# A change to a kernel

A Trainium2 kernel in raw Bass. Each change is traced through the code before it is run; then its result is given, and at the end why.

## The inputs

From the reference program:

~~~python
D_MODEL = 1024
BATCH = 1
SEQ = 512
DEPTH = 2
PLE_DIM = 256
N_EVEN = (DEPTH + 1) // 2
N_ODD = DEPTH // 2
A_WIDTH = D_MODEL // 2
A_GROUPS = 4
A_GROUP_DIM = A_WIDTH // A_GROUPS
A_CHUNK = 128
B_HEADS = 4
B_HEAD_DIM = (D_MODEL // 2) // B_HEADS
B_WIDTH = B_HEADS * B_HEAD_DIM
B_CONV = 4
B_CHUNK = 64
C_HEADS = 8
C_HEAD_DIM = D_MODEL // (2 * C_HEADS)
C_VALUE_DIM = 2 * C_HEAD_DIM
Q_BLOCK = 128
D_FF = 4 * D_MODEL
EVEN_IN = 2 * A_WIDTH + 4 * B_WIDTH + 2 * B_HEADS
NORM_EPS = 1e-6
RES_SCALE = 0.5
CHUNK = 64
CONV_DIM = D_MODEL // 2
CONV_WIDTH = 3
HG_HEADS = 4
HG_DK = 128
HG_DV = (D_MODEL // 2) // HG_HEADS
HG_FDIM = HG_HEADS * HG_DK
HG_WIDTH = HG_HEADS * HG_DV
SB_HEADS = 16
SB_HEAD_DIM = D_MODEL // SB_HEADS
SB_WIDTH = SB_HEADS * SB_HEAD_DIM
D_FF_2 = 4 * D_MODEL
N_EVEN_2 = (DEPTH + 1) // 2
N_ODD_2 = DEPTH // 2
AB_IN = 3 * CONV_DIM + 2 * HG_FDIM + 2 * HG_WIDTH
AB_MIX = CONV_DIM + HG_WIDTH
EPS = 1e-6
_drawn_inputs = setup_inputs
def setup_inputs(seed=0):
    out = dict(first_inputs(seed))
    for name, value in second_inputs(seed + 1).items():
        if name != "x":
            out[name + "_2"] = value
    return out
def setup_inputs(seed=0):
    import zlib
    import numpy as np
    out = dict(_drawn_inputs(seed))
    spreads = {}
    factors = {'gmlp_v_gain': 3.249,
     'attn_q_gain': 2.854,
     'attn_k_gain': 3.046,
     'ln_ple': 4.688,
     'norm_mix_2': 6.713,
     'norm_mlp_2': 46.01,
     'hg_norm_2': 200.0,
     'lb_logits_2': 8.0,
     'q_norm_2': 200.0,
     'k_norm_2': 200.0,
     'w_qkv_2': 8.0,
     'w_out_c_2': 8.0}
    for name, (base, spread) in spreads.items():
        noise = np.random.default_rng([zlib.crc32(name.encode()), seed]).standard_normal(out[name].shape)
        drawn = base * np.exp(spread * noise) if base else spread * noise
        out[name] = __import__('jax').numpy.asarray(drawn.astype(out[name].dtype))
    for name, factor in factors.items():
        out[name] = (out[name] * factor).astype(out[name].dtype)
    return out
~~~

## The kernel

This version passes the check below. Parts that the changes do not touch are left out, as marked.

~~~python
import math
from contextlib import ExitStack
import concourse.bass as bass
from concourse import mybir
F32 = mybir.dt.float32
F32R = mybir.dt.float32r
I32 = mybir.dt.int32
U32 = mybir.dt.uint32
ALU = mybir.AluOpType
ACT = mybir.ActivationFunctionType
AX_X = mybir.AxisListType.X
P = 128
T = 512
NT = T // P
# ... lines 15 to 24 left out
        self.sem, self.names, self.n = sem, list(names), 0
# ... lines 26 to 49 left out
def program(nc: bass.Bass, dram, out, upto="end"):
    rows, col, n_tables = vector_rows()
    ctx = ExitStack()
    with ctx:
        def sb(name, shape, dt=F32):
            return ctx.enter_context(nc.sbuf_tensor(name, shape, dt))
        def sem(name):
            return ctx.enter_context(nc.semaphore(name))
# ... lines 58 to 68 left out
        ident = sb("ident", [P, P])
# ... lines 70 to 72 left out
        upper_s = sb("upper_s", [P, P])
        lower_s = sb("lower_s", [P, P])
        ident_r = sb("ident_r", [P, P], F32R)
        barred = sb("barred", [P, P], F32R)
# ... lines 77 to 87 left out
        pair = [ctx.enter_context(nc.psum_tensor(f"pair{i}", [P, 2, T], F32)) for i in range(3)]
# ... lines 89 to 154 left out
        def take(shape):
            n = int(math.prod(shape))
            a = arena[:, arena_at[0]:arena_at[0] + n]
            arena_at[0] += n
            assert arena_at[0] <= scratch_size, arena_at
            if len(shape) == 2:
                a = a.rearrange("p (a b) -> p a b", b=shape[1])
            if len(shape) == 3:
                a = a.rearrange("p (a b c) -> p a b c", b=shape[1], c=shape[2])
            return a
# ... lines 165 to 361 left out
        def setup_scalar(act):
            setup_loads(act)
            for n in range(8):
                act.wait_ge(x_turned, n + 1)
                nc.scalar.activation(h[:, n, :], ps[2 + n % 2][:, :], ACT.Copy).then_inc(x_copied, 1)
            act.wait_ge(small_load, n_small)
            nc.scalar.activation(neg_exp_a, gates_b[:, 0:4], ACT.Exp).then_inc(acted, 1)
            act.wait_ge(for_act, 1)
            nc.scalar.activation(small[:, 40:42], small[:, 38:40], ACT.Exp).then_inc(acted, 1)
            act.wait_ge(for_act, 2)
            nc.scalar.activation(small[:, 56:68], small[:, 44:56], ACT.Exp).then_inc(acted, 1)
# ... lines 373 to 413 left out
        def ada_finish(v, layer):
            v.wait_ge(ada_turned, 6 * layer + 8)
            at = 48 * layer
            nc.vector.tensor_tensor(mod[:, at:at + 48], ps[6][:, 0:48], vt[:, col["ada_b_2"] + at:col["ada_b_2"] + at + 48],
                                    ALU.add).then_inc(mod_ready, 1)
# ... lines 419 to 423 left out
        def setup_vector(v):
# ... lines 425 to 458 left out
            for i in range(2):
                link(nc.vector.tensor_tensor(lam_in[:, 2 * i, :], lam_in[:, 2 * i, :], lam_in[:, 2 * i + 1, :], ALU.mult))
                link(nc.vector.tensor_reduce(small[:, 38 + i:39 + i], lam_in[:, 2 * i, :], AX_X, ALU.add))
# ... lines 462 to 470 left out
            link(nc.vector.tensor_scalar(lam, small[:, 40:41], small[:, 41:42], LAM_INIT, ALU.subtract, ALU.add))
            link(nc.vector.tensor_scalar(neg_lam, lam, -1.0, None, ALU.mult))
            link(nc.vector.tensor_tensor(small[:, 68:72], small[:, 56:60], small[:, 60:64], ALU.add))
            link(nc.vector.tensor_tensor(small[:, 68:72], small[:, 68:72], small[:, 64:68], ALU.add))
            link(nc.vector.reciprocal(small[:, 72:76], small[:, 68:72]))
            link(nc.vector.tensor_tensor(lb, small[:, 56:60], small[:, 72:76], ALU.mult))
            link(nc.vector.tensor_scalar(one_minus_lb, lb, -1.0, 1.0, ALU.mult, ALU.add))
# ... lines 478 to 489 left out
        X, M = (x_hi, x_lo), (m_hi, m_lo)
# ... lines 491 to 514 left out
        def norm_add(v, i, k):
# ... lines 516 to 518 left out
            nc.vector.tensor_tensor(rb[:, 1, :], rb[:, 1, :], squares(k), ALU.add).then_inc(*norm_dve(f"acc{k}"))
# ... lines 520 to 542 left out
        def norm_root(act, i):
# ... lines 544 to 547 left out
            nc.scalar.activation(rs[:, :], rb[:, 1, :], ACT.Exp, scale=-0.5).then_inc(*norm_act("rstd"))
# ... lines 549 to 561 left out
        def full_low(v, i, k, tiles):
            f = FULL.index(i)
            v.wait_ge(*full_act.at(f, f"hi{k}"))
            nc.vector.scalar_tensor_tensor(out=x_lo[:, k, :], in0=tiles[:, k % 3, :], scalar=norm_gain(i, k)[1],
                                           in1=x_hi[:, k, :].bitcast(F32), op0=ALU.add,
# ... lines 567 to 582 left out
        def gate_col(block2_layer, half, n):
            if block2_layer is None:
                return 1.0
            c = 48 * block2_layer + 24 * half + 16 + n
            return mod[:, c:c + 1]
        def add_chunk(v, q, j, n, gate, wide=False):
            v.wait_ge(*done(q, j))
            bank = ps[j] if wide else ps[j % 2]
            nc.vector.scalar_tensor_tensor(out=h[:, n, :], in0=bank[:, :], scalar=gate, in1=h[:, n, :],
                                           op0=ALU.mult, op1=ALU.add).then_inc(bank_free[j], 1)
        OUTS = ["out_e", "out_o", "out_ab", "out_c"]
        out_done, out_added = sem("out_done"), sem("out_added")
        def out_count(name, half, n):
            return 4 * (2 * OUTS.index(name) + half) + n // 2 + 1
        def in_bank_0(name, half):
            return half == 0 and name in ("out_o", "out_c")
        def half_bank(name, half, n):
            return ps[0] if in_bank_0(name, half) else ps[n % 2]
        def half_part(pe, name, half, n, places, mixed=None):
            q, j = quads[name] + half, n // 2
            bank = half_bank(name, half, n)
            hi, lo = M
            for k in places:
                if k == 0:
                    pe.wait_ge(*ready(q, j))
                if k == 0 and in_bank_0(name, half):
                    pe.wait_ge(*(half_added(name, half, n - 1) if n else freed(q - 1, 3)))
                elif k == 0:
# ... lines 611 to 613 left out
                    if half and n == 0:
                        pe.wait_ge(out_added, out_count(name, 0, 6))
                    if n >= 2 and n % 2 == 0:
                        pe.wait_ge(out_added, out_count(name, half, n - 2))
                    if n >= 2 and n % 2:
                        pe.wait_ge(*freed(q, j - 1))
                if mixed is not None:
                    pe.wait_ge(*mixed(4 * half + k))
                at, x = 2 * k + n % 2, 4 * half + k
# ... lines 623 to 627 left out
        def half_done(name, half, n):
            return done(quads[name] + half, n // 2) if n % 2 else (out_done, out_count(name, half, n))
        def half_added(name, half, n):
            return freed(quads[name] + half, n // 2) if n % 2 else (out_added, out_count(name, half, n))
        def add_half(v, name, half, n, gate):
            v.wait_ge(*half_done(name, half, n))
            nc.vector.scalar_tensor_tensor(out=h[:, n, :], in0=half_bank(name, half, n)[:, :], scalar=gate,
                                           in1=h[:, n, :], op0=ALU.mult, op1=ALU.add
# ... lines 636 to 682 left out
        def mlp_scalar(act, i, norm_before, next_norm):
            mid_hi, _ = mlp_tiles(i)[1]
            if norm_before in RAW_INTO:
                norm_root(act, norm_before)
            for u, q, quarter in mlp_quarters(act, i):
# ... lines 688 to 693 left out
                for n in range(8):
# ... lines 695 to 699 left out
                    nc.scalar.activation(mid_hi[:, n, :], tt[:, n % 3, :], ACT.Copy).then_inc(*mlp_act(f"hi{n}"))
# ... lines 701 to 753 left out
        ple_pe = Steps(sem("ple_pe"), ["p0", "p1"] + [f"proj{n}" for n in range(8)])
        ple_act = Steps(sem("ple_act"), ["p0", "p1"])
        ple_dve = Steps(sem("ple_dve"), [f"mul{n}" for n in range(8)] + ["add"])
# ... lines 757 to 759 left out
        def ple_tensor(pe, i, norm_before):
            q = quads[f"ple{i}"]
            def turned_p():
                pe.wait_ge(ple_load, 32 * i + 32)
                pe.wait_ge(*freed(q - 1, 3))
                for k in range(2):
                    for b in range(NT):
                        last = nc.tensor.transpose(ps[3 + k][:, b * P:(b + 1) * P], p_in[:, b, k * P:(k + 1) * P], ident[:, :])
                    last.then_inc(*ple_pe(f"p{k}"))
                norm_tensor(pe, norm_before)
            for n in range(8):
# ... lines 771 to 774 left out
                if n < 2:
                    pe.wait_ge(*ple_act.at(i, "p1"))
# ... lines 777 to 782 left out
        def ple_scalar(act, i, norm_before, next_norm):
            for k in range(2):
                act.wait_ge(*ple_pe.at(i, f"p{k}"))
                nc.scalar.activation(p_t[:, k, :], ps[3 + k][:, :], ACT.Copy).then_inc(*ple_act(f"p{k}"))
# ... lines 787 to 798 left out
        def ple_vector(v, i, norm_before, next_norm):
# ... lines 800 to 808 left out
            for n in range(8):
# ... lines 810 to 818 left out
                nc.vector.tensor_tensor(h[:, n, :], h[:, n, :], tt[:, n % 3, :], ALU.add).then_inc(ple_add, 1)
# ... lines 820 to 825 left out
        ple_dve.names.remove("add")
        ple_add = sem("ple_add")
        def rsqrt(act, steps, unit, name, src, dst, tmp, scale):
            nc.scalar.activation(tmp, src, ACT.Ln, scale=scale, bias=eps_col).then_inc(*steps(f"{name}_ln"))
            act.wait_ge(*steps.at(unit, f"{name}_ln"))
            nc.scalar.activation(dst, tmp, ACT.Exp, scale=-0.5).then_inc(*steps(f"{name}_rs"))
# ... lines 832 to 841 left out
        def gmlp_tensor(pe):
# ... lines 843 to 851 left out
            for g in range(4):
# ... lines 853 to 860 left out
                for b in range(NT):
                    last = nc.tensor.transpose(ps[4][:, b * P:(b + 1) * P], gm_xc[:, b * P:(b + 1) * P], ident[:, :])
# ... lines 863 to 870 left out
        def gmlp_scalar(act):
# ... lines 872 to 880 left out
            for g in range(4):
# ... lines 882 to 886 left out
                nc.scalar.activation(gm_nat.rearrange("p b t -> p (b t)"), ps[4][:, :], ACT.Copy).then_inc(*gmlp_act("nat"))
# ... lines 888 to 890 left out
                nc.scalar.activation(m_hi[:, g, :], tt[:, 0, :], ACT.Copy).then_inc(*gmlp_act("hi"))
        def gmlp_vector(v):
            for g in range(4):
# ... lines 894 to 896 left out
                nc.vector.scalar_tensor_tensor(out=gm_xc, in0=ps[2][:, :], scalar=-1.0 / P, in1=gm_v, op0=ALU.mult,
                                               op1=ALU.add).then_inc(*gmlp_dve("xc"))
# ... lines 899 to 903 left out
                nc.vector.scalar_tensor_tensor(out=blocks(gm_s), in0=blocks(ps[5][:, :]), scalar=vt[:, c:c + 1],
                                               in1=over_blocks(gmlp_bs[:, g, :]), op0=ALU.mult,
                                               op1=ALU.add).then_inc(*gmlp_dve("s"))
# ... lines 907 to 920 left out
        def gates_turn(pe):
            pe.wait_ge(*gates_act.at(0, "raw"))
            for b in range(NT):
                last = nc.tensor.transpose(ps[5][:, b * 8:b * 8 + 8], ga_raw[0:8, b * P:(b + 1) * P], ident[0:8, 0:8])
# ... lines 925 to 929 left out
        def gates_scalar(act):
            act.wait_ge(*gates_pe.at(0, "logits"))
            nc.scalar.activation(ga_raw[0:8, :], ps[6][0:8, :], ACT.Copy).then_inc(*gates_act("raw"))
# ... lines 933 to 939 left out
            nc.scalar.activation(ga_e, ga_e, ACT.Exp, scale=-1.0).then_inc(*gates_act("exp"))
            act.wait_ge(*gates_act.at(0, "exp"))
            nc.scalar.activation(ga_e, ga_e, ACT.Ln, bias=1.0).then_inc(*gates_act("ln"))
        def gates_first(v):
            v.wait_ge(*gates_pe.at(0, "turn"))
            logits = ps[5][:, 0:32].rearrange("p (b e) -> p b e", e=8)
            nc.vector.tensor_tensor(ga_x, logits[:, :, 4:8], gates_b[:, 4:8].unsqueeze(1).to_broadcast([P, NT, 4]),
                                    ALU.add).then_inc(*gates_dve("x"))
            nc.vector.tensor_copy(small[:, 37:38], ones[:, 0:1]).then_inc(*gates_dve("copy"))
        def gates_rest(v):
            v.wait_ge(*gates_act.at(0, "ln"))
            nc.vector.scalar_tensor_tensor(out=ga_x, in0=ga_x, scalar=0.0, in1=ga_e, op0=ALU.max,
                                           op1=ALU.add).then_inc(*gates_dve("sp"))
            v.wait_ge(*gates_dve.at(0, "sp"))
            nc.vector.tensor_tensor(g_nat[:, :, :], ga_x, neg_exp_a.unsqueeze(1).to_broadcast([P, NT, 4]),
# ... lines 955 to 982 left out
        delta_act = Steps(sem("delta_act"), ["kb", "kd", "vb"]
# ... lines 984 to 996 left out
        def delta_tensor(pe):
# ... lines 998 to 1027 left out
            for u in range(4):
# ... lines 1029 to 1040 left out
                def turned(bank, src, step):
                    for b in range(NT):
                        s = slice(b * P, (b + 1) * P)
                        last = nc.tensor.transpose(ps[bank][:, s], src[:, s], ident[:, :])
# ... lines 1045 to 1101 left out
        def delta_scalar(act):
            def decays_first(u):
                act.wait_ge(*dfront_pe.at(u, "rows_g"))
                nc.scalar.activation(dl_eg, ps[2][:, :], ACT.Exp).then_inc(*dfront_act("eg"))
                act.wait_ge(*dfront_dve.at(u, "gc_col"))
                nc.scalar.activation(egcol, gccol, ACT.Exp).then_inc(*dfront_act("egc"))
            def decays_rest(u):
                act.wait_ge(*dfront_dve.at(u, "dt_arg"))
                nc.scalar.activation(dl_dt, dl_dt, ACT.Exp).then_inc(*dfront_act("dt"))
                act.wait_ge(*dfront_dve.at(u, "kd_arg"))
                nc.scalar.activation(kdcol, kdcol, ACT.Exp).then_inc(*dfront_act("kd_col"))
# ... lines 1113 to 1126 left out
            def z_raw(u):
                act.wait_ge(*done(quads["delta"] + u, 3))
                nc.scalar.activation(dl_z, ps[1][:, :], ACT.Copy).then_inc(bank_free[3], 1)
# ... lines 1130 to 1132 left out
            def o_high(u):
                act.wait_ge(*delta_out_dve.at(u, "o_g"))
                nc.scalar.activation(m_hi[:, 4 + u, :], tt[:, 0, :], ACT.Copy).then_inc(*delta_out_act("o_hi"))
# ... lines 1136 to 1146 left out
            for u in range(4):
                def scaled(dst, src, cols, step):
                    for b in range(NT):
                        s = slice(b * P, (b + 1) * P)
                        last = nc.scalar.activation(dst[:, s], src[:, s], ACT.Copy, scale=cols[:, b:b + 1])
                    last.then_inc(*delta_act(step))
                def taken(dst, bank, step, n=T):
                    act.wait_ge(*delta_pe.at(u, {"y": "turn"}.get(step[0], step[0]) + step[1:]))
                    nc.scalar.activation(dst, ps[bank][:, 0:n], ACT.Copy).then_inc(*delta_act(step))
                act.wait_ge(*delta_pe.at(u, "k_turn"))
                act.wait_ge(*dfront_dve.at(u, "be"))
                scaled(dl_kb, ps[6], becol, "kb")
# ... lines 1159 to 1196 left out
                nc.scalar.activation(dl_o, ps[2][:, :], ACT.Copy).then_inc(*delta_out_act("o_raw"))
# ... lines 1198 to 1201 left out
        def delta_vector(v):
# ... lines 1203 to 1206 left out
            def conv(u, i, steps=range(4)):
                x, buf = (("q", dl_q), ("k", dl_k), ("v", dl_v))[i]
                src = ps[i % 2]
                for n in steps:
# ... lines 1211 to 1215 left out
                    else:
                        v.wait_ge(*dconv_dve.at(u, f"{x}_tap{n - 1}"))
                        ins = nc.vector.scalar_tensor_tensor(out=buf[:, n:T], in0=src[:, 0:T - n], scalar=t,
                                                             in1=buf[:, n:T], op0=ALU.mult, op1=ALU.add)
# ... lines 1220 to 1225 left out
            def columns(u):
# ... lines 1227 to 1234 left out
                for b in range(NT):
                    last = nc.vector.tensor_scalar(dl_bdiag[:, b, :], ident[:, :], bcol[:, b:b + 1], -1.0, ALU.mult, ALU.mult)
# ... lines 1237 to 1284 left out
            for u in range(4):
# ... lines 1286 to 1293 left out
                nc.vector.tensor_copy(blocks(dl_x), over_blocks(ident[:, :])).then_inc(*delta_dve("x_i"))
                nc.vector.tensor_copy(blocks(dl_y), over_blocks(ident[:, :])).then_inc(*delta_dve("y_i"))
# ... lines 1296 to 1317 left out
                for l in range(1, LEVELS):
# ... lines 1319 to 1324 left out
                    nc.vector.tensor_tensor(left(dl_x, n), left(dl_x, n), packed(ps[4][:, 0:T // 2], n), ALU.add
# ... lines 1326 to 1347 left out
                for b in range(3):
# ... lines 1349 to 1352 left out
                    else:
                        v.wait_ge(*delta_pe.at(u, f"o{b}"))
                        nc.vector.scalar_tensor_tensor(out=dl_s, in0=dl_s, scalar=decay[:, b:b + 1],
                                                       in1=ps[5][:, s], op0=ALU.mult, op1=ALU.add
# ... lines 1357 to 1373 left out
        class Front:
            def __init__(self, name, out, q, k, v, nat):
                self.out, self.raw = out, name == "attn"
                self.quad, self.q, self.k, self.v, self.nat = name, q, k, v, nat
                self.q_summed, self.k_summed, self.v_turned = (sem(f"{name}_{x}") for x in ("q_sum", "k_sum", "v_turn"))
                self.q_rooted = Steps(sem(f"{name}_q_root"), ["sq", "q_ln", "q_rs"])
                self.k_rooted = Steps(sem(f"{name}_k_root"), ["sq", "k_ln", "k_rs"])
                self.v_nat, self.q_n, self.k_n = (sem(f"{name}_{x}") for x in ("v_nat", "q_n", "k_n"))
# ... lines 1382 to 1403 left out
            def parts(self, pe, u, i, half):
                if (u, i) in OUT_BESIDE:
                    for n, ks in OUT_BESIDE[u, i][half]:
                        half_part(pe, self.out, 0, n, ks)
                    return
                if (u, i) == (6, 1):
                    return self.part(pe, "v", 7, range(4 * half, 4 * half + 4))
                x, w, ks = ((("v", u, range(0, 4)), ("v", u, range(4, 8))),
                            (("q", u + 2, range(0, 3)), ("q", u + 2, range(3, 6))),
                            (("q", u + 2, range(6, 8)), ("k", u + 2, range(0, 3))),
                            (("k", u + 2, range(3, 6)), ("k", u + 2, range(6, 8))))[i][half]
# ... lines 1415 to 1433 left out
            def v_turn(self, pe, w, bank_read):
# ... lines 1435 to 1440 left out
                for b in range(NT):
                    last = nc.tensor.transpose(ps[1][:, b * P:(b + 1) * P], v[:, b * P:(b + 1) * P], ident[:, :])
                last.then_inc(self.v_turned, 1)
            def taken(self, act, x, w, buf):
# ... lines 1445 to 1447 left out
                nc.scalar.activation(buf, bank[:, :], ACT.Copy).then_inc(bank_free[j % 4], 1)
# ... lines 1449 to 1472 left out
            def v_natural(self, act, w):
                act.wait_ge(self.v_turned, w + 1)
                nc.scalar.activation(self.nat, ps[1][:, :], ACT.Copy).then_inc(self.v_nat, 1)
# ... lines 1476 to 1483 left out
        N_ITEMS = 8 * NT
# ... lines 1485 to 1488 left out
        def rising(g):
            u, b = divmod(g, NT)
            return u, b, b, (b + 1) * P
# ... lines 1492 to 1508 stand in the diff
        def at_col(g, what):
            c = 8 * (g % 4) + 2 * ("max", "sum", "inv", "lam").index(what)
            return at_small[:, c:c + 2]
        def at_bank(u):
            return ps[1] if u < 7 else ps[7]
        def attn_constants():
            for c in range(NT):
                last = nc.vector.tensor_scalar(at_bias[:, c * P:(c + 1) * P], idx[:, :], -1.0, float(384 - c * P),
                                               ALU.mult, ALU.add)
            last.then_inc(bias_made, 1)
            nc.vector.wait_ge(bias_made, 1)
            nc.vector.tensor_scalar(at_o, at_bias, 0.0, BIG, ALU.is_lt, ALU.mult).then_inc(bias_made, 1)
            nc.vector.wait_ge(bias_made, 2)
            nc.vector.tensor_tensor(at_bias, at_bias, at_o, ALU.add).then_inc(bias_made, 1)
            nc.vector.wait_ge(bias_made, 3)
            nc.vector.tensor_scalar(at_dist, at_bias, -1.0, None, ALU.mult).then_inc(bias_made, 1)
        def attn_tensor(pe):
            f = at_front
            def scores(g):
                if g >= N_ITEMS:
                    return
                u, i, b, n = item(g)
# ... lines 1531 to 1545 stand in the diff
                pe.wait_ge(f.v_nat, u + 1)
                if u + 2 < 8:
                    pe.wait_ge(*f.q_rooted.at(u + 2, "q_ln"))
                for kb in range(NT):
                    last = nc.tensor.matmul(at_bank(u)[:, kb * P:T], at_nat[:, kb * P:(kb + 1) * P], at_w[:, kb, kb * P:T],
                                            start=(kb == 0), stop=(kb == NT - 1), skip_group_check=True)
# ... lines 1552 to 1563 left out
            f.q_sum(pe, 1, ps[1])
            for g in range(N_ITEMS):
                u, i, b, n = item(g)
                f.parts(pe, u, i, 0)
# ... lines 1568 to 1574 stand in the diff
                f.parts(pe, u, i, 1)
                if i == 3:
                    values(u)
                scores(g + 3)
# ... lines 1579 to 1585 left out
        def attn_scalar(act):
            f = at_front
            def exps(g):
                if g >= N_ITEMS:
                    return
# ... lines 1591 to 1597 stand in the diff
                act.wait_ge(at_pv, u + 1)
                nc.scalar.activation(at_o, at_bank(u)[:, :], ACT.Copy).then_inc(*at_mix("o_raw"))
                act.wait_ge(*at_mix.at(u, "o_raw"))
                nc.scalar.activation(at_sq, at_o, ACT.Square).then_inc(*at_mix("o_sq"))
# ... lines 1602 to 1604 left out
            def o_high(u):
                act.wait_ge(at_o_t, u + 1)
                nc.scalar.activation(m_hi[:, u, :], tt[:, 0, :], ACT.Copy).then_inc(at_o_hi, 1)
# ... lines 1608 to 1624 left out
            for g in range(N_ITEMS):
# ... lines 1626 to 1638 left out
                act.wait_ge(at_turn, g + 1)
                nc.scalar.activation(at_w[:, 0:b + 1, b * P:(b + 1) * P],
                                     pair[g % 3][:, 0, 0:n].rearrange("p (k t) -> p k t", t=P), ACT.Copy).then_inc(at_kept, 1)
# ... lines 1642 to 1649 left out
                    f.squared(act, "k", u + 2)
            raw(7)
            o_root(7, ps[6])
            o_high(7)
# ... lines 1654 to 1670 stand in the diff
                                               op1=ALU.mult).then_inc(at_o_t, 1)
            def rest(u):
# ... lines 1673 to 1679 stand in the diff
            full_low(v, 3, 0, at_w)
            f.rooted(v, "q", 0)
            full_low(v, 3, 1, at_w)
            f.rooted(v, "k", 0)
# ... lines 1684 to 1689 left out
            full_low(v, 3, 5, at_w)
            full_low(v, 3, 6, at_w)
            full_low(v, 3, 7, at_w)
            maxima(0)
# ... lines 1694 to 1700 stand in the diff
                nc.vector.tensor_scalar(at_col(g, "lam"), at_col(g, "inv"), neg_lam, None, ALU.mult).then_inc(*at_share("lam"))
                nc.vector.tensor_scalar(p0, p0, at_col(g, "inv")[:, 0:1], None, ALU.mult).then_inc(*at_share("p0"))
                v.wait_ge(*at_share.at(g, "p0"))
                nc.vector.scalar_tensor_tensor(out=p0, in0=p1, scalar=at_col(g, "lam")[:, 1:2], in1=p0, op0=ALU.mult,
                                               op1=ALU.add).then_inc(*at_share("diff"))
                for n_out in out_ends(u, i, 0):
                    add_half(v, "out_o", 0, n_out, 1.0)
                if g == 0:
                    f.rooted(v, "k", 1)
# ... lines 1710 to 1716 stand in the diff
                    f.k_normal(v, u + 1, k_gain)
                if i == 2 and u:
                    rest(u - 1)
                for n_out in out_ends(u, i, 1):
# ... lines 1721 to 1724 left out
        st_q, st_k = [take([T]) for _ in range(2)], [take([T]) for _ in range(2)]
        st_v, st_nat = take([T]), take([T])
        st_log = [take([2, T]) for _ in range(3)]
        st_sp, st_sum = take([2, T]), take([2, T])
        st_w = take([2 * NT, T]).rearrange("p (r k) t -> p r k t", r=2)
        st_front = Front("stick", "out_c", st_q, st_k, st_v, st_nat)
# ... lines 1731 to 1736 stand in the diff
            return ps[1] if u < 7 else ps[7]
        def stick_tensor(pe):
            f = st_front
            def scores(g):
                if g >= N_ITEMS:
                    return
                u, i, b, n = rising(g)
                if i == 0:
# ... lines 1745 to 1760 stand in the diff
                for kb in range(NT):
                    for r in range(2):
                        last = nc.tensor.matmul(pv_bank(u)[64 * r:64 * r + 64, kb * P:T],
                                                st_nat[:, kb * P + 64 * r:kb * P + 64 * r + 64],
                                                st_w[:, r, kb, kb * P:T], start=(kb == 0), stop=(kb == NT - 1),
                                                skip_group_check=True)
                last.then_inc(st_pv, 1)
# ... lines 1768 to 1776 left out
            for g in range(N_ITEMS):
                u, i, b, n = rising(g)
                f.parts(pe, u, i, 0)
                pe.wait_ge(st_weight, g + 1)
                for r in range(2):
                    for kb in range(b + 1):
                        last = nc.tensor.transpose(pair[g % 3][:, r, kb * P:(kb + 1) * P],
                                                   st_log[g % 3][:, r, kb * P:(kb + 1) * P], ident[:, :])
                last.then_inc(st_turn, 1)
# ... lines 1786 to 1795 left out
        def stick_scalar(act):
            f = st_front
            def soft(g):
                if g >= N_ITEMS:
                    return
                u, i, b, n = rising(g)
                buf = st_log[g % 3][:, :, 0:n]
                act.wait_ge(st_z, g + 1)
                nc.scalar.activation(buf, pair[g % 3][:, :, 0:n], ACT.Abs).then_inc(*st_soft("abs"))
                act.wait_ge(*st_soft.at(g, "abs"))
                nc.scalar.activation(buf, buf, ACT.Exp, scale=-1.0).then_inc(*st_soft("exp"))
                act.wait_ge(*st_soft.at(g, "exp"))
                nc.scalar.activation(buf, buf, ACT.Ln, bias=1.0).then_inc(*st_soft("ln"))
            def mixed(u):
                act.wait_ge(st_pv, u + 1)
                nc.scalar.activation(m_hi[:, u, :], pv_bank(u)[:, :], ACT.Copy).then_inc(st_hi, 1)
# ... lines 1812 to 1820 left out
            for g in range(N_ITEMS):
                u, i, b, n = rising(g)
                buf = st_log[g % 3][:, :, 0:n]
                act.wait_ge(*st_item.at(g, "lw"))
                nc.scalar.activation(buf, buf, ACT.Exp).then_inc(st_weight, 1)
# ... lines 1826 to 1829 left out
                if i == 2:
                    f.squared(act, "q", u + 2)
                    f.v_natural(act, u)
# ... lines 1833 to 1842 stand in the diff
                    f.taken(act, "v", 7, sq[:, 0, :])
                if i == 3:
                    f.squared(act, "k", u + 2)
            mixed(7)
        def stick_vector(v):
            f = st_front
            k_gain = vt[:, col["k_norm_2"]:col["k_norm_2"] + 1]
            def rest(u):
# ... lines 1851 to 1858 stand in the diff
                sp, total = st_sp[:, :, 0:n], st_sum[:, :, 0:n]
                v.wait_ge(*st_soft.at(g, "ln"))
                nc.vector.scalar_tensor_tensor(out=sp, in0=z, scalar=0.0, in1=buf, op0=ALU.max, op1=ALU.add
                                               ).then_inc(*st_item("sp"))
# ... lines 1863 to 1870 stand in the diff
                    rest(u - 1)
                if i == 1 and u < 7:
                    f.q_normal(v, u + 1, q_gain_s)
# ... lines 1874 to 1876 left out
                                               ).then_inc(*st_item("lb"))
                v.wait_ge(*st_item.at(g, "lb"))
                nc.vector.tensor_tensor(buf[:, :, 0:n - 1], buf[:, :, 0:n - 1], total[:, :, 1:n], ALU.subtract
# ... lines 1880 to 1885 stand in the diff
        hg_qs, hg_ks, hg_bs, hg_gs, hg_scs = take([2, T]), take([2, T]), take([2, T]), take([2, T]), take([2, T])
        hg_f, hg_v, hg_reset, hg_es, hg_zs = take([T]), take([T]), take([T]), take([2, T]), take([2, T])
        hg_eb, hg_qd, hg_kd, hg_kn, hg_vn, hg_o = (take([T]) for _ in range(6))
# ... lines 1889 to 1918 left out
        def hgrn_tensor(pe):
            def whole(q_j, ks=range(ND)):
                dense(pe, *q_j, x_hi, x_lo, ks=ks)
            def turned(bank, src, step):
                for b in range(NT):
                    s = slice(b * P, (b + 1) * P)
                    last = nc.tensor.transpose(ps[bank][:, s], src[:, s], ident[:, :])
# ... lines 1926 to 2008 left out
        def hgrn_scalar(act):
            def conv(n):
                if n:
                    act.wait_ge(*conv_dve.at(n - 1, "t"))
                for c, buf in enumerate((cv_b, cv_c)):
                    q, j = conv_chunk(n, c)
                    act.wait_ge(*done(q, j))
                    nc.scalar.activation(buf, ps[j % 2][:, :], ACT.Copy).then_inc(bank_free[j], 1)
            def conv_high(n):
                act.wait_ge(*conv_dve.at(n, "t"))
                nc.scalar.activation(m_hi[:, n, :], tt[:, 0, :], ACT.Copy).then_inc(*conv_act("hi"))
# ... lines 2020 to 2032 left out
            def plain(u, x, buf):
                q, j = hgrn_chunk(u, x)
                act.wait_ge(*done(q, j))
                nc.scalar.activation(buf, ps[j % 2][:, :], ACT.Copy).then_inc(bank_free[j], 1)
            def decay(u, l):
# ... lines 2038 to 2042 left out
                nc.scalar.activation(e, e, ACT.Exp, scale=-1.0).then_inc(*steps(f"e{l}"))
# ... lines 2044 to 2046 left out
            def o_high(u):
                act.wait_ge(*hout_dve.at(u, "o_g"))
                nc.scalar.activation(m_hi[:, 4 + u, :], tt[:, 0, :], ACT.Copy).then_inc(*hout_act("o_hi"))
# ... lines 2050 to 2059 left out
            for u in range(4):
                decay(u, 1)
                nc.scalar.activation(hg_eb, hg_bs[:, u % 2, :], ACT.Exp).then_inc(*hgrn_act("eb"))
                decay(u, 2)
                act.wait_ge(*hgrn_dve.at(u, "kd_arg"))
                nc.scalar.activation(hg_kd, hg_kd, ACT.Exp).then_inc(*hgrn_act("kd"))
# ... lines 2066 to 2069 left out
                nc.scalar.activation(hg_vn, ps[7][:, :], ACT.Copy).then_inc(*hgrn_act("vn"))
                decay(u, 4)
                act.wait_ge(*hgrn_pe.at(u, "k_turn"))
                nc.scalar.activation(hg_kn, ps[5][:, :], ACT.Copy).then_inc(*hgrn_act("kn"))
# ... lines 2074 to 2086 left out
                nc.scalar.activation(hg_o, ps[2][:, :], ACT.Copy).then_inc(*hout_act("o_raw"))
# ... lines 2088 to 2091 left out
        def hgrn_vector(v):
# ... lines 2093 to 2096 left out
            def conv(n):
# ... lines 2098 to 2104 left out
                for s in (1, 2):
                    v.wait_ge(*conv_dve.at(n, f"y{s - 1}"))
                    nc.vector.scalar_tensor_tensor(out=cv_y[:, s:T], in0=cv_u[:, 0:T - s], scalar=taps[2 - s],
                                                   in1=cv_y[:, s:T], op0=ALU.mult, op1=ALU.add
# ... lines 2109 to 2115 left out
            def forget(u):
                q, j = hgrn_chunk(u, "f")
                v.wait_ge(*freed(q, j))
                nc.vector.tensor_scalar(hg_f, hg_f, one_minus_lb[:, u:u + 1], lb[:, u:u + 1], ALU.mult, ALU.add
                                        ).then_inc(*hfront_dve("f"))
                v.wait_ge(*hfront_dve.at(u, "f"))
                nc.vector.tensor_scalar(hg_ks[:, u % 2, :], hg_f, -1.0, 1.0, ALU.mult, ALU.add).then_inc(*hfront_dve("k"))
# ... lines 2123 to 2127 left out
            def summed(u):
                v.wait_ge(*hfront_act.at(u, "ln"))
                nc.vector.tensor_tensor_scan(hg_bs[:, u % 2, :], hg_reset, hg_f, 0.0, ALU.mult, ALU.add
                                             ).then_inc(*hfront_dve("b"))
                v.wait_ge(*hfront_dve.at(u, "b"))
            def to_boundary(u, l):
# ... lines 2134 to 2138 left out
                nc.vector.tensor_tensor(neighbours(hg_es[:, g % 2, :], l), b,
                                        b[:, :, n // 2 - 1:n // 2].to_broadcast([P, T // n, n]), ALU.subtract
# ... lines 2141 to 2154 left out
            def take_level(u, l):
# ... lines 2156 to 2158 left out
                mask = higher(level[:, l, :], l).unsqueeze(1).to_broadcast([P, NT, P // n, n // 2]).bitcast(U32)
# ... lines 2160 to 2184 left out
            for u in range(4):
# ... lines 2186 to 2188 left out
                kd_last = blocks(hg_bs[:, u % 2, :])[:, :, P - 1:P].to_broadcast([P, NT, P])
# ... lines 2190 to 2192 left out
                nc.vector.tensor_tensor(blocks(hg_scs[:, u % 2, :]), blocks(ps[5][:, :]), over_blocks(ident[:, :]), ALU.mult
# ... lines 2194 to 2235 left out
                for b in (1, 2):
                    s, last_token = slice(b * P, (b + 1) * P), (b + 1) * P - 1
                    v.wait_ge(*hgrn_dve.at(u, f"s{b - 1}"))
                    nc.vector.scalar_tensor_tensor(out=hg_s[:, b, :], in0=hg_s[:, b - 1, :],
                                                   scalar=hg_eb[:, last_token:last_token + 1], in1=ps[7][:, s],
                                                   op0=ALU.mult, op1=ALU.add).then_inc(*hgrn_dve(f"s{b}"))
# ... lines 2242 to 2296 left out
        def finish_tensor(pe):
            for i in range(8):
                b, half = divmod(i, 2)
                if i >= 2:
                    pe.wait_ge(*fin_act.at(0, f"b{i - 2}"))
                for n in range(4):
                    last = nc.tensor.transpose(ps[2 + i % 2][:, n * P:(n + 1) * P],
                                               h[:, 4 * half + n, b * P:(b + 1) * P], ident[:, :])
                last.then_inc(*fin_pe(f"b{i}"))
        def finish_scalar(act):
            for i in range(8):
                b, half = divmod(i, 2)
                act.wait_ge(*fin_pe.at(0, f"b{i}"))
                nc.scalar.activation(out_rows[:, b, half * T:(half + 1) * T], ps[2 + i % 2][:, :],
                                     ACT.Copy).then_inc(*fin_act(f"b{i}"))
# ... lines 2312 to 2319 left out
        def _(sp):
# ... lines 2321 to 2324 left out
        def _(pool):
# ... lines 2326 to 2328 left out
        def _(pe):
# ... lines 2330 to 2336 left out
        def _(act):
# ... lines 2338 to 2344 left out
        def _(v):
# ... lines 2346 to 2371 left out
~~~

## The check

Each version is built for the chip and then run in the instruction-level simulator with its race detector on. The run must end, and the outputs must be finite and agree with the reference within bounds. A version can fail by a data race, a semaphore race, a deadlock, NaN or inf, wrong values, a read of memory that it has not written, or a refusal by the build. The simulator fills memory that was never written with NaN and refuses most reads of bytes that still belong to an earlier tile.

## Change 1, to the kernel above

~~~diff
--- before.py
+++ after.py
@@ -1492,17 +1492,15 @@
         arena_at[0] = 0
         at_q, at_k = [take([T]) for _ in range(2)], [take([T]) for _ in range(2)]
         at_v, at_nat = take([T]), take([T])
-        at_pr = [take([2, T]) for _ in range(2)]
+        at_pr = [take([2, T]) for _ in range(3)]
         at_w = take([NT, T])
         at_bias, at_o, at_sq, at_rb, at_ln = take([T]), take([T]), take([T]), take([T]), take([T])
-        at_dist = sb("at_dist", [P, T], F32R)[:, :]
-        at_eyes = sb("at_eyes", [P, 2, P], F32R)
-        at_eye = [at_eyes[:, i, :] for i in range(2)]
+        at_dist = sb("at_dist", [P, T])[:, :]
         at_small = take([4 * 8])
         bias_made = sem("bias_made")
         at_front = Front("attn", "out_o", at_q, at_k, at_v, at_nat)
         at_z, at_turn, at_pv, at_o_summed = sem("at_z"), sem("at_turn"), sem("at_pv"), sem("at_o_sum")
-        at_max, at_exp, at_kept, at_eyed = sem("at_max"), sem("at_exp"), sem("at_kept"), sem("at_eyed")
+        at_max, at_exp, at_kept, at_sloped = sem("at_max"), sem("at_exp"), sem("at_kept"), sem("at_sloped")
         at_share = Steps(sem("at_share"), ["inv", "lam", "p0", "diff"])
         at_mix = Steps(sem("at_mix"), ["o_raw", "o_sq", "o_ln", "o_rs"])
         at_o_t, at_o_hi, at_o_lo = sem("at_o_t"), sem("at_o_hi"), sem("at_o_lo")
@@ -1531,15 +1529,12 @@
                 if i == 0:
                     pe.wait_ge(f.q_n, u + 1)
                     pe.wait_ge(f.k_n, u + 1)
-                    pe.wait_ge(at_eyed, u + 1)
                 if g >= 3:
                     pe.wait_ge(at_kept, g - 2)
                 for r in range(2):
                     half = slice(64 * r, 64 * r + 64)
-                    nc.tensor.matmul(pair[g % 3][:, r, 0:n], at_q[u % 2][half, b * P:(b + 1) * P],
-                                     at_k[u % 2][half, 0:n], start=True, stop=False)
-                for r in range(2):
-                    last = nc.tensor.matmul(pair[g % 3][:, r, 0:n], at_eye[u % 2], at_dist[:, T - n:T], start=False, stop=True)
+                    last = nc.tensor.matmul(pair[g % 3][:, r, 0:n], at_q[u % 2][half, b * P:(b + 1) * P],
+                                            at_k[u % 2][half, 0:n], start=True, stop=True)
                 last.then_inc(at_z, 1)
             def values(u):
                 pe.wait_ge(at_kept, NT * u + NT)
@@ -1568,7 +1563,7 @@
                 pe.wait_ge(*at_share.at(g, "diff"))
                 for kb in range(b + 1):
                     last = nc.tensor.transpose(pair[g % 3][:, 0, kb * P:(kb + 1) * P],
-                                               at_pr[g % 2][:, 0, kb * P:(kb + 1) * P], ident[:, :])
+                                               at_pr[g % 3][:, 0, kb * P:(kb + 1) * P], ident[:, :])
                 last.then_inc(at_turn, 1)
                 if i == 0 and u:
                     o_sum(u - 1, ps[1])
@@ -1591,7 +1586,7 @@
                 u, i, b, n = item(g)
                 act.wait_ge(at_max, g + 1)
                 for r in range(2):
-                    nc.scalar.activation(at_pr[g % 2][:, r, 0:n], pair[g % 3][:, r, 0:n], ACT.Exp,
+                    nc.scalar.activation(at_pr[g % 3][:, r, 0:n], at_pr[g % 3][:, r, 0:n], ACT.Exp,
                                          bias=at_col(g, "max")[:, r:r + 1], accum_out=at_col(g, "sum")[:, r:r + 1]
                                          ).then_inc(at_exp, 1)
             def raw(u):
@@ -1654,17 +1649,21 @@
         def attn_vector(v):
             f = at_front
             k_gain = vt[:, col["attn_k_gain"]:col["attn_k_gain"] + 1]
-            def eye(u):
-                if u == 0:
-                    v.wait_ge(bias_made, 4)
-                nc.vector.tensor_scalar(at_eye[u % 2], ident[:, :], 0.5 ** (u + 1), None, ALU.mult).then_inc(at_eyed, 1)
             def maxima(g):
                 if g >= N_ITEMS:
                     return
                 u, i, b, n = item(g)
                 v.wait_ge(at_z, g + 1)
-                nc.vector.tensor_reduce(at_col(g, "max"), pair[g % 3][:, :, 0:n], AX_X, ALU.max, negate=True
-                                        ).then_inc(at_max, 1)
+                if g == 0:
+                    v.wait_ge(bias_made, 4)
+                if g >= 3:
+                    v.wait_ge(at_turn, g - 2)
+                sloped = at_pr[g % 3][:, :, 0:n]
+                nc.vector.scalar_tensor_tensor(out=sloped, in0=at_dist[:, T - n:T].unsqueeze(1).to_broadcast([P, 2, n]),
+                                               scalar=0.5 ** (u + 1), in1=pair[g % 3][:, :, 0:n], op0=ALU.mult,
+                                               op1=ALU.add).then_inc(at_sloped, 1)
+                v.wait_ge(at_sloped, g + 1)
+                nc.vector.tensor_reduce(at_col(g, "max"), sloped, AX_X, ALU.max, negate=True).then_inc(at_max, 1)
             def turned_o(u):
                 v.wait_ge(*at_mix.at(u, "o_rs"))
                 nc.vector.scalar_tensor_tensor(out=tt[:, 0, :], in0=at_o, scalar=sub_gain, in1=at_rb, op0=ALU.mult,
@@ -1673,7 +1672,6 @@
                 v.wait_ge(at_o_hi, u + 1)
                 nc.vector.tensor_tensor(m_lo[:, u, :], tt[:, 0, :], m_hi[:, u, :].bitcast(F32), ALU.subtract
                                         ).then_inc(at_o_lo, 1)
-            eye(0)
             v.wait_ge(*norm_act.at(3, "rstd"))
             full(v, 3, 0, at_w)
             full(v, 3, 1, at_w)
@@ -1694,7 +1692,7 @@
             maxima(1)
             for g in range(N_ITEMS):
                 u, i, b, n = item(g)
-                p0, p1 = at_pr[g % 2][:, 0, 0:n], at_pr[g % 2][:, 1, 0:n]
+                p0, p1 = at_pr[g % 3][:, 0, 0:n], at_pr[g % 3][:, 1, 0:n]
                 v.wait_ge(at_exp, 2 * g + 2)
                 nc.vector.reciprocal(at_col(g, "inv"), at_col(g, "sum")).then_inc(*at_share("inv"))
                 v.wait_ge(*at_share.at(g, "inv"))
@@ -1710,7 +1708,6 @@
                 maxima(g + 2)
                 if i == 0 and u < 7:
                     f.q_normal(v, u + 1, q_gain_o)
-                    eye(u + 1)
                 if i == 1 and u:
                     turned_o(u - 1)
                 if i == 1 and u < 7:
@@ -1731,6 +1728,10 @@
         st_z, st_turn, st_pv = sem("st_z"), sem("st_turn"), sem("st_pv")
         st_soft = Steps(sem("st_soft"), ["abs", "exp", "ln"])
         st_weight, st_kept, st_hi = sem("st_weight"), sem("st_kept"), sem("st_hi")
+        st_diag, st_masked = sem("st_diag"), sem("st_masked")
+        st_seen = at_dist
+        def st_kept_by(g):
+            return 3 * (g // NT) + g % NT
         st_item = Steps(sem("st_item"), ["sp", "sum", "lb", "lw"])
         st_lo = sem("st_lo")
         def pv_bank(u):
@@ -1745,16 +1746,17 @@
                     pe.wait_ge(f.q_n, u + 1)
                     pe.wait_ge(f.k_n, u + 1)
                 if g >= 3:
-                    pe.wait_ge(st_kept, g - 2)
+                    pe.wait_ge(st_diag, g - 2)
+                    if st_kept_by(g - 3):
+                        pe.wait_ge(st_kept, st_kept_by(g - 3))
                 for r in range(2):
                     half = slice(64 * r, 64 * r + 64)
-                    nc.tensor.matmul(pair[g % 3][:, r, 0:n], st_q[u % 2][half, b * P:(b + 1) * P],
-                                     st_k[u % 2][half, 0:n], start=True, stop=False)
-                for r in range(2):
-                    last = nc.tensor.matmul(pair[g % 3][:, r, n - P:n], ident_r[:, :], barred[:, :], start=False, stop=True)
+                    last = nc.tensor.matmul(pair[g % 3][:, r, 0:n], st_q[u % 2][half, b * P:(b + 1) * P],
+                                            st_k[u % 2][half, 0:n], start=True, stop=True)
                 last.then_inc(st_z, 1)
             def values(u):
-                pe.wait_ge(st_kept, NT * u + NT)
+                pe.wait_ge(st_kept, st_kept_by(NT * u + 3))
+                pe.wait_ge(st_diag, NT * u + NT)
                 pe.wait_ge(f.v_nat, u + 1)
                 if u + 2 < 8:
                     pe.wait_ge(*f.q_rooted.at(u + 2, "q_ln"))
@@ -1833,10 +1835,11 @@
                 if i == 3:
                     f.q_root(act, u + 2, ps[1])
                 soft(g + 2)
-                act.wait_ge(st_turn, g + 1)
-                nc.scalar.activation(st_w[:, :, 0:b + 1, b * P:(b + 1) * P],
-                                     pair[g % 3][:, :, 0:n].rearrange("p r (k t) -> p r k t", t=P), ACT.Copy
-                                     ).then_inc(st_kept, 1)
+                if b:
+                    act.wait_ge(st_turn, g + 1)
+                    nc.scalar.activation(st_w[:, :, 0:b, b * P:(b + 1) * P],
+                                         pair[g % 3][:, :, 0:n - P].rearrange("p r (k t) -> p r k t", t=P), ACT.Copy
+                                         ).then_inc(st_kept, 1)
                 if i == 0 and u < 7:
                     f.taken(act, "v", u, st_v)
                 if (u, i) == (6, 1):
@@ -1851,8 +1854,18 @@
                 v.wait_ge(st_hi, u + 1)
                 nc.vector.tensor_tensor(m_lo[:, u, :], pv_bank(u)[:, :], m_hi[:, u, :].bitcast(F32), ALU.subtract
                                         ).then_inc(st_lo, 1)
+            def diagonal(g):
+                u, i, b, n = rising(g)
+                v.wait_ge(st_turn, g + 1)
+                if g >= NT:
+                    v.wait_ge(st_pv, u)
+                nc.vector.tensor_tensor(st_w[:, :, b, b * P:(b + 1) * P], pair[g % 3][:, :, n - P:n],
+                                        upper_s[:, :].unsqueeze(1).to_broadcast([P, 2, P]), ALU.mult).then_inc(st_diag, 1)
+            nc.vector.memset(st_seen[:, 0:T - P], 1.0)
+            nc.vector.tensor_copy(st_seen[:, T - P:T], lower_s[:, :]).then_inc(st_masked, 1)
             f.q_normal(v, 0, q_gain_s)
             f.k_normal(v, 0, k_gain)
+            v.wait_ge(st_masked, 1)
             for g in range(N_ITEMS):
                 u, i, b, n = rising(g)
                 z, buf = pair[g % 3][:, :, 0:n], st_log[g % 3][:, :, 0:n]
@@ -1863,8 +1876,11 @@
                 v.wait_ge(*st_item.at(g, "sp"))
                 for r in range(2):
                     back = st_sp[:, r, 0:n][:, ::-1]
-                    last = nc.vector.tensor_tensor_scan(st_sum[:, r, 0:n][:, ::-1], back, back, 0.0, ALU.add, ALU.max)
+                    last = nc.vector.tensor_tensor_scan(st_sum[:, r, 0:n][:, ::-1], back, st_seen[:, T - n:T][:, ::-1], 0.0,
+                                                        ALU.add, ALU.mult)
                 last.then_inc(*st_item("sum"))
+                if g:
+                    diagonal(g - 1)
                 for n_out in out_ends(*divmod(g - 1, NT), 1):
                     add_half(v, "out_c", 0, n_out, gate_col(1, 0, n_out))
                 if i == 1 and u:
@@ -1880,6 +1896,7 @@
                                         ).then_inc(*st_item("lw"))
                 for n_out in out_ends(u, i, 0):
                     add_half(v, "out_c", 0, n_out, gate_col(1, 0, n_out))
+            diagonal(N_ITEMS - 1)
             add_half(v, "out_c", 0, 7, gate_col(1, 0, 7))
             rest(7)
         arena_at[0] = 0
~~~

### Trace

1. Hunks in order.
 - Attention allocation: `at_pr` goes from 2 to 3 buffers of [2, T]; `at_dist` becomes F32; the eyes go; `at_eyed` becomes `at_sloped`.
 - `scores` (attention): the distance matmul and the `at_eyed` wait go.
 - Transposes, exps, `p0`/`p1`: index `g % 3`; the exp reads SBUF in place.
 - `maxima`: slope and add from PSUM into `at_pr`, then the reduction from SBUF; `eye` goes.
 - Stick semaphores: `st_diag`, `st_masked`, the alias `st_seen = at_dist`, `st_kept_by`.
 - Stick `scores`/`values`: barred matmul removed, waits split.
 - Stick scalar: copy only blocks 0..b-1, none at b = 0.
 - Stick vector: `diagonal`, mask construction, scan with (add, mult), `diagonal(g - 1)` after the scan, `diagonal(N_ITEMS - 1)` at the end.

2. Space. The attention arena is q/k 2048, v/nat 1024, `at_pr` 3072, `at_w` 2048, five [T] 2560, small 32: 10784 floats. The stick arena is 2048 + 1024 + 3072 + 2048 + 4096 = 12288 floats and already satisfies `assert arena_at[0] <= scratch_size`. The new total is lower, so the assertion holds. `at_eyes` frees 1 KiB. Offsets of `at_w`, `at_bias` and `at_o` move up 1024 floats; the call site of `attn_constants` and the earlier arena tenants are left out, so that overlap is not decidable here.

3. The removed `v.wait_ge(bias_made, 4)` in `eye(0)`: who now orders `at_dist`? `maxima(0)` waits `bias_made` 4 before its first read. All later reads are on the same queue behind it. PE no longer reads `at_dist`, so the `at_eyed` wait guards nothing else.

4. Operands of the slope instruction: `in0` is SBUF [P, 2, n] by a zero step, `in1` is PSUM `pair[g % 3][:, :, 0:n]`, output SBUF. One PSUM tensor input is within the VectorE rule in the Trainium skill's PSUM page. The value is dist * 0.5**(u+1) + qk, the same sum the identity matmul made, from the same columns `T - n:T`.

5. Does the reduction read stale bytes? `v.wait_ge(at_sloped, g + 1)` stands between. The skill's VectorE page requires such a semaphore, and it is present. Exp waits `at_max` g+1; the two halves r are disjoint and each is in place elementwise.

6. Reuse of `at_pr`. g = 0, 1, 2 use fresh slots. `maxima(3)` runs in vector iteration 1 and waits `at_turn` 1: transposes(0) finished, and they had waited for `diff` of item 0, so p1's read and exp(0) are finished too. `maxima(31)` waits `at_turn` 29, transposes(28), slot 1. Each case names the tenant three items back.

7. Can that wait deadlock? `maxima(g + 2)` waits `at_z` g+3 from `scores(g + 2)`, which PE issues at the end of iteration g-1, after transposes(g-1). The new wait asks for `at_turn` g, the same transposes. It adds no edge beyond the `at_z` wait. PSUM: transposes overwrite `pair[g % 3]` only after `diff`, later than the slope read.

8. Stick mask. `st_seen` columns 0..383 are ones, 384..511 are `lower_s`. Are old readers done? They are VectorE slope reads, each covered by its `at_sloped` wait. The memset has no increment of its own; the following copy increments `st_masked`, waited before the loop. VectorE is strict FIFO in the skill, and the copy is behind the memset, so its completion also covers the memset.

9. Scan by hand, reversed: state = (sp + state) * seen. For n = 128, row 5, assuming `lower_s` is strict (its fill is left out): columns 127..5 give 0; column 4 gives sp4; column 3 gives sp3+sp4. The later `total[:, :, 1:n]` subtraction gives 0 at column 4, as needed. For n = 512 the window is all of `st_seen`, diagonal block last. Barred entries now have finite z; max(z,0) plus the log is finite and times 0 is 0. Their weight is cleared by `upper_s` after transposition, where partition is key and free is query. Orientation matches; whether a NaN might arise from inf depends on z, which is finite.

10. Coverage of `st_w`. `values` reads block kb at columns `kb * P:T`. For item b, ScalarE writes blocks 0..b-1 and VectorE writes block b. For b = 0 only the diagonal. b = 3: 0, 1, 2 by ScalarE, 3 by VectorE. Nothing read is unwritten.

11. Counts. `st_kept_by`: g = 0..7 gives 0, 1, 2, 3, 3, 4, 5, 6, matching one copy per nonzero b. `scores(3)` waits `st_diag` 1 and no kept count; `scores(7)` waits `st_diag` 5 and kept 3, item 4 having no copy. `values(7)` waits kept 24 and diag 32. Totals are 24 and 32.

12. WAR on `st_w`: `diagonal(4)` waits `st_pv` 1, so `values(0)` finished. For ScalarE the matching wait is `mixed(u)`'s `st_pv`, whose call lines are left out. Its first write of a unit is now at b = 1, later than before.

13. Deadlock with `diagonal(g - 1)` in iteration g. It waits `st_turn` g, transposes(g-1), needing `st_weight` g, needing `lw` of g-1, finished a vector iteration ago. At u = 0, `values(0)` in PE iteration 3 waits `diagonal(3)`, vector iteration 4, which first needs `ln` of item 4: ScalarE iteration 2, from `scores(4)` in PE iteration 1. `scores(4)` needs `diagonal(1)`, vector iteration 2. `diagonal(4)` in vector iteration 5 needs `values(0)`, free once iteration 4 has run. `diagonal(31)` after the loop needs transposes(31), whose inputs are done. The printed graph is acyclic.

14. PSUM banks at that point. After `st_turn` g+1, ScalarE reads `pair[g % 3][:, :, 0:n - P]` and VectorE reads `[:, :, n - P:n]`. These are the same two banks, disjoint columns, b ≥ 1, with no wait between the two engines. The skill says reads against reads by two engines in one bank and quadrant collide on the chip. Memory contents are not in conflict, both are reads, and the next writer waits for both `st_diag` and `st_kept`. Whether the check counts unordered reads of a bank as a conflict is not shown. This stays an open hazard; ordinary overlap detection has nothing to flag.

15. Weighing. Value algebra, coverage, counts and ordering close. The riskiest new access is the VectorE diagonal read beside the ScalarE copy in one pair; its protection against PE overwriting is `pe.wait_ge(st_diag, g - 2)` together with the kept wait, but read against read is unordered. The likely outcome is a pass, with a bank conflict report as the leading alternative.

Verdict before the run: it passes the check (chance of passing: 71 in 100).

### Result

The version failed with a data race.

~~~text
PsumBankConflict: PSUM bank conflict (core 0): Activation READ(pair1) and the earlier DVE READ(pair1) both use PSUM bank 4, partitions 0-31, and nothing orders them: the earlier instruction is DVE instruction #1470 and engine Activation is only synchronized with DVE instructions through #1466.
Prior Instruction I-18438 : DVE TensorTensor wait:S[st_turn]>=2 out=[dt.float32@arena_set+8832:[[12288, 128], [2048, 2], [1, 128]]] in=[dt.float32@pair1_set+128:[[1024, 128], [512, 2], [1, 128]], dt.float32@upper_s_set:[[128, 128], [0, 2], [1, 128]]] op=AluOpType.mult  update:S[st_diag]++1
Current Instruction I-14771 : ACT Activation wait:S[st_turn]>=2 out=[dt.float32@arena_set+8320:[[12288, 128], [2048, 2], [1, 128]]] in=[dt.float32@pair1_set:[[1024, 128], [512, 2], [1, 128]], 0, 1, 0] func=ActivationFunctionType.Copy  update:S[st_kept]++1
~~~

## Trying a fix

Step 14 found it: the copy (I-14771) and `diagonal` (I-18438) wait only `st_turn` >= 2, both reading pair1, bank 4; Activation is synchronized through DVE #1466, not #1470. The repair must order them: the copy waits for `st_diag`, adding only DVE work that needs no later copy.

~~~diff
--- before.py
+++ after.py
@@ -1838,4 +1838,5 @@
                 if b:
                     act.wait_ge(st_turn, g + 1)
+                    act.wait_ge(st_diag, g + 1)
                     nc.scalar.activation(st_w[:, :, 0:b, b * P:(b + 1) * P],
                                          pair[g % 3][:, :, 0:n - P].rearrange("p r (k t) -> p r k t", t=P), ACT.Copy
~~~

`diagonal` increments `st_diag` once per item, so g + 1 orders each copy behind its own item's diagonal. The new risk is a cycle: `diagonal(g)` follows item g + 1's scan, which needs `soft(g + 1)`, issued one ScalarE iteration before this copy. The half-0 adds in between come from PE work ahead of transposes(g), and item 31 has its call after the loop. No space changes. Values past this point, and left-out waits, remain the risk. Chance of passing: 85 in 100.

The patched version passed the check.

The run confirms that ordering the copy after `diagonal` of its own item clears the conflict, and that the added wait closes no cycle; the patched version was not run on a chip. The patch cures the fault. It gives up any overlap of the two reads of one item. The forecast's place for the half-0 adds rests partly on the left-out `out_ends`. The check reports no other place.

## Why change 1 failed

The deciding rule is on the Trainium skill's PSUM page: accesses by two engines to one bank and quadrant must be ordered, disjoint columns and two reads included. Before the change, one ScalarE copy read all the turned blocks, with no VectorE read beside it.

On a chip, reads that overlap in time raise `PSUM_COLLISION` and mostly return wrong data, by the skill page; that they overlap here is not run.

The trace in hindsight. Step 14 found the exact pair and the missing wait, and recalled that reads against reads collide. It then left the matter open with "Whether the check counts unordered reads of a bank as a conflict is not shown", and added "ordinary overlap detection has nothing to flag". The check runs a race detector and fails a version for a data race, and the skill says to guard PSUM by bank and quadrant, not by address. The lack of order was already established there; what was missing was to apply that rule to the forecast.

Step 15 weighed this certain lack of order as a mere alternative and forecast a pass. Its claim that "ordering" closes was false, since step 14 had found this pair unordered. Step 14's remark "Memory contents are not in conflict" is true but does not decide a bank conflict.

Step 13 took `scores(4)` to be issued in PE iteration 1 of the stick part; that call is left out, so "The printed graph is acyclic" claimed more than was printed. The patched version, with one more wait, has no deadlock in the simulator.

To carry over. When a change lets two of TensorE, ScalarE and VectorE access one PSUM bank and quadrant, two reads included, look for a wait, or a chain of waits, that orders the two accesses; disjoint columns and a common producer wait do not order them.
